# A change to a kernel

A Trainium2 kernel in Tile. Each change is traced through the code before it is run; then its result is given, and at the end why.

## The inputs

From the reference program:

~~~python
D_MODEL = 1024
BATCH = 1
SEQ = 256
DEPTH = 2
HEAD_DIM = 64
ROT_DIM = HEAD_DIM // 4
ROPE_THETA = 500000.0
BLOCK = 128
NORM_EPS = 1e-6
RWKV_HEADS = 6
RWKV_WIDTH = RWKV_HEADS * HEAD_DIM
DECAY_RANK = 64
ICL_RANK = 64
GN_EPS = 64e-5
DECAY_SCALE = math.exp(-0.5)
DSA_HEADS = 4
DSA_WIDTH = DSA_HEADS * HEAD_DIM
IDX_HEADS = 8
IDX_DIM = 32
IDX_ROT_DIM = IDX_DIM // 4
DSA_TOPK = 256
DIL_WINDOWS = (128, 512, 2048)
DIL_RATES = (1, 4, 16)
DIL_GROUPS = 3
DIL_HEADS_PER_GROUP = 2
DIL_HEADS = DIL_GROUPS * DIL_HEADS_PER_GROUP
DIL_WIDTH = DIL_HEADS * HEAD_DIM
MIX_WIDTH = RWKV_WIDTH + DSA_WIDTH + DIL_WIDTH
PLE_DIM = 256
RWKV_COLS = (RWKV_WIDTH, RWKV_WIDTH, RWKV_WIDTH, RWKV_WIDTH, DECAY_RANK, ICL_RANK)
RWKV_IN_WIDTH = 4 * RWKV_WIDTH + DECAY_RANK + ICL_RANK
DSA_COLS = (DSA_WIDTH, HEAD_DIM, HEAD_DIM, IDX_HEADS * IDX_DIM, IDX_DIM, IDX_HEADS, DSA_WIDTH)
DSA_IN_WIDTH = 2 * DSA_WIDTH + 2 * HEAD_DIM + IDX_HEADS * IDX_DIM + IDX_DIM + IDX_HEADS
def setup_inputs(seed=0):
    out = dict(first_inputs(seed))
    for name, value in second_inputs(seed + 1).items():
        if name != "x":
            out[name + "_2"] = value
    return out
def setup_inputs(seed=0):
    import zlib
    import numpy as np
    out = dict(_drawn_inputs(seed))
    spreads = {}
    factors = {'rwkv_w_up': 4.274,
     'rwkv_k_k': 6.485,
     'rwkv_k_a': 3.984,
     'rwkv_ln_g': 4.562,
     'rwkv_ln_b': 8.0,
     'ple_norm_g': 5.807,
     'attn_norm_2': 6.714,
     'ffn_norm_2': 2.727,
     'mem_norm_2': 8.0,
     'conv_b_2': 5.52,
     'a_gate_b_2': 8.0,
     'a_cmp_b1_2': 8.0,
     'a_cmp_b2_2': 8.0,
     'kv_norm_2': 7.92,
     'b_fgate_2': 5.691,
     'final_norm_2': 2.956}
    for name, (base, spread) in spreads.items():
        noise = np.random.default_rng([zlib.crc32(name.encode()), seed]).standard_normal(out[name].shape)
        drawn = base * np.exp(spread * noise) if base else spread * noise
        out[name] = __import__('jax').numpy.asarray(drawn.astype(out[name].dtype))
    for name, factor in factors.items():
        out[name] = (out[name] * factor).astype(out[name].dtype)
    return out
~~~

## The kernel

This version passes the check below. Parts that the changes do not touch are left out, as marked.

~~~python
# ... lines 1 to 5 stand in the diff
import concourse.tile as tile
from concourse import mybir
from concourse._compat import with_exitstack
F32 = mybir.dt.float32
F32R = mybir.dt.float32r
I32 = mybir.dt.int32
AF = mybir.ActivationFunctionType
ALU = mybir.AluOpType
AX = mybir.AxisListType
PSUM = bass.MemoryType.PSUM
DRAM = bass.MemoryType.DRAM
P = 128
S = 256
# ... lines 19 to 22 left out
BIG = 1e30
# ... lines 24 to 26 left out
DECAY = math.exp(-0.5)
RW_H = 6
RW_T = 3
RW_OFF_DSA = 1664
RW_OFF_DIL = 2600
CH = 64
# ... lines 33 to 36 left out
SLOT = 592
def _layout():
    widths = [
        ("ident", 128), ("amask", 128), ("bmask", 128), ("m16", 64), ("ind", 2),
        ("tri", 256), ("dil", 3 * 384), ("rope_s", 2 * 32), ("rope_i", 2 * 16), ("rope_f", 2 * 128), ("rope_c", 128),
# ... lines 42 to 48 left out
def _constants():
    lay, width = _layout()
    c = np.zeros((P, width), np.float32)
    def put(name, a):
        o, w = lay[name]
        a = np.asarray(a, np.float32)
        c[: a.shape[0], o:o + w] = a.reshape(a.shape[0], w)
    r = np.arange(P)
    q2 = np.arange(S).reshape(NT, P)
    put("ident", np.eye(P))
    tri = np.where(r[None, :] > r[:, None], BIG, 0.0)
    put("tri", np.concatenate([np.zeros((P, P)), tri], 1))
    def span(allowed):
        keep = [allowed(q2[t][:, None], np.arange(P * (t + 1))[None, :]) for t in range(NT)]
        return np.concatenate([np.where(k, 0.0, BIG) for k in keep], 1)
    dil = [
        span(lambda q, k: (k <= q) & (q - k <= 128)),
        span(lambda q, k: (k <= q) & ((q - k) % 4 == 0)),
        span(lambda q, k: (k <= q) & ((q - k) % 16 == 0)),
# ... lines 68 to 93 left out
class Ev:
    def __init__(self, n=1):
        self.n, self.at, self.parts = n, 0.0, []
    @property
    def t(self):
        return max((p.t for p in self.parts), default=self.at) if self.n <= 0 else math.inf
# ... lines 100 to 105 left out
RATE = {"DVE": (0.069, 1 / 960), "ACT": (0.045, 1 / 1140), "POOL": (0.15, 1 / 475), "DMA": (0.0, 128 * 4 / 360e3), "SP": (0.475, 0.0)}
FIFO = {"wraw", "whi", "wlo", "pt", "sm", "sv", "mn", "ls", "zs", "yv", "gth", "irs", "mh", "rs_y", "ss", "junk", "diag"}
class At:
# ... lines 109 to 111 left out
    def t(self):
        self.clock.settle()
        return max((o.end for o in self.ops), default=0.0) + self.lag
class Op:
    __slots__ = ("lane", "cost", "deps", "start", "end", "ready")
    def __init__(self, lane, cost, deps, end=math.inf):
        self.lane, self.cost, self.deps, self.end = lane, cost, deps, end
class Clock:
    PAST = 4.0
    def __init__(self):
        self.now, self.dirty, self.pending = 0.0, False, []
        self.free = {name: 0.0 for name in RATE}
        self.free["SP"] = 0.55
        self.used, self.last, self.owner, self.slots = {}, {}, {}, {}
# ... lines 126 to 132 left out
    def of_pool(self, pool):
        return [op for name in self.names.get(pool, ()) for op in self.last.get(name, {}).values()]
    def follows(self, pool, old):
        self.prior[pool] = self.of_pool(old)
    def gap(self, a, b):
        if a == b:
            return 0.0 if a == "PE" else 0.125
        if b == "DMA":
            return 0.65
        return {"DMA": 1.0}.get(a, self.reach if "PE" in (a, b) else 0.13)
    @staticmethod
    def region(ap):
        if ap.space == DRAM:
            return ap.name, 0, 1, 0, 1
        row = math.prod(ap.tensor.shape[1:])
        p0, f0 = divmod(ap.offset, row)
        return ap.name, p0, p0 + ap.ap[0][1], f0, f0 + 1 + sum((n - 1) * abs(s) for s, n in list(ap.ap)[1:])
    def before(self, reads, writes=(), lane=None):
        deps = []
        for ap in reads:
            if lane and lane != "PE" and ap.space == PSUM:
                deps += [op for other, op in self.last.get(ap.name, {}).items() if other not in (lane, "PE")]
        for aps, write in ((reads, False), (writes, True)):
            for ap in aps:
# ... lines 157 to 162 left out
                if write and name in self.owner and name not in self.used:
                    (key, bufs), live = self.owner[name], self.slots.setdefault(self.owner[name][0], [])
                    if len(live) == bufs:
                        deps += self.last[live.pop(0)].values()
                    live.append(name)
        return deps
    def mark(self, op, reads, writes):
        for aps, write in ((reads, False), (writes, True)):
            for ap in aps:
                name, p0, p1, f0, f1 = self.region(ap)
                self.last.setdefault(name, {})[op.lane] = op
# ... lines 174 to 179 left out
    def when(self, lane, ops):
        self.settle()
        return max((o.end + self.gap(o.lane, lane) for o in ops), default=0.0)
    def put(self, lane, cost, reads, writes, issuer=None):
        deps = self.before(reads, writes, lane)
        if issuer:
            first = Op(issuer, 0.475 if issuer == "SP" else 1.0, deps)
            self.pending.append(first)
            deps = [first]
        op = Op(lane, cost, deps)
        self.mark(op, reads, writes)
# ... lines 191 to 193 left out
    def settle(self):
# ... lines 195 to 197 left out
        free = dict(self.free)
        wait = {}
        ready = {name: [] for name in free}
        for i, op in enumerate(self.pending):
            op.end = math.inf
        left = {}
        def release(op, i):
            op.ready = max((d.end + self.gap(d.lane, op.lane) for d in op.deps), default=0.0)
            ready[op.lane].append((i, op))
        for i, op in enumerate(self.pending):
            n = 0
            for d in set(op.deps):
                if d.end == math.inf:
# ... lines 211 to 215 left out
        order = []
        while True:
            best = None
            for lane, ops in ready.items():
                f = free[lane]
                for j, (i, op) in enumerate(ops):
                    key = (max(f, op.ready), i)
                    if best is None or key < best[0]:
                        best = (key, lane, j)
            if best is None:
                break
            (start, _), lane, j = best
            _, op = ready[lane].pop(j)
            op.start, op.end = start, start + op.cost
            free[lane] = op.end
            order.append(op)
# ... lines 232 to 236 left out
        for op in order:
            if op.start < self.now - self.PAST:
                self.free[op.lane] = op.end
# ... lines 240 to 243 left out
class Stream:
# ... lines 245 to 247 left out
    def t(self):
        return self.when if isinstance(self.when, float) else self.when.t
class Flow:
    def __init__(self):
        self.t, self.free, self.lock, self.cur, self.clock = 0.0, {}, False, None, Clock()
        self.credit, self.turn, self.nth = 0, Ev(0), -1
        self.table = AF.Exp
        self.plan = Plan()
        self.quiet, self.issue, self.lanes, self.work = False, 0.0, [0.0] * 4, {}
    def note(self, lane, name, ins, issuer=None, func=None):
        reads, writes = ([x.bass_ap for x in xs_ if hasattr(x, "bass_ap")] for xs_ in (ins.ins, ins.outs))
        n = max(math.prod(x.shape[1:]) for x in reads + writes)
        fixed, rate = RATE[lane]
# ... lines 261 to 266 stand in the diff
                cost -= n * rate / 2
            cost += 0.06 * (len(reads) - {"tensor_scalar": 1, "scalar_tensor_tensor": 2}.get(name, len(reads)))
        elif lane == "ACT":
            table = {AF.Ln: AF.Ln, AF.Silu: AF.Silu, AF.Exp: AF.Exp, AF.Tanh: AF.Exp}.get(func, self.table)
# ... lines 271 to 276 stand in the diff
            dma = max(1.2 * cost, 0.04 / 16 * runs)
            node = self.plan.add(issuer, 0.45 if issuer == "SP" else 1.0, reads, writes, ins, issuer != "SP", dma)
        else:
            port = lane == "POOL"
# ... lines 281 to 287 stand in the diff
                    cost += 1.28
        self.clock.now = self.t
        op = self.clock.put(lane, cost, reads, writes, issuer)
        if self.cur is not None and not self.quiet:
            self.cur.ops.append(op)
    def product(self, ins, passes, out, st, mv):
        n, m = math.prod(mv.shape[1:]), math.prod(st.shape[1:])
        node = self.plan.add("PE", 0.0, (st, mv), (out,), ins)
        r0, r1, c0, c1 = (x // 32 for ap in (st, out) for x in (Clock.region(ap)[1], Clock.region(ap)[2] + 31))
# ... lines 297 to 308 stand in the diff
        t = start = max(self.issue, self.clock.when("PE", self.clock.before((st, mv), (out,))), *(self.lanes[i] for i in lanes))
        share = st.shape[0] / P
        left = cycles
        while left > 0:
            k = int(t / TICK + 1e-9)
            rate = 2400 if self.work.get(k - 1, 0) >= BUSY else 1200
            n = min(left, max((k + 1) * TICK - t, 1e-6) * rate)
            self.work[k] = self.work.get(k, 0) + n * share
            t += n / rate
            left -= n
        t += 0.0024
        self.issue = start + 0.02
        for i in lanes:
            self.lanes[i] = t
        self.t = max(self.t, t)
        self.clock.mark(Op("PE", t - start, (), t), (st, mv), (out,))
    def slack(self):
        k = int(self.t / TICK)
        return self.work.get(k, 0) + self.work.get(k - 1, 0) * (k + 1 - self.t / TICK) < LOW
    def need(self, *aps):
        at = At(self.clock, self.clock.before(aps), 0.2)
        if at.t > self.t:
            yield at
    def mine(self, lag=0.0):
        s = self.cur
        s.ops = [o for o in s.ops if o.deps or o.end > self.t]
        return At(self.clock, s.ops, PACE[self.nth][0] + lag)
    def set(self, ev):
        ev.n -= 1
        ev.parts.append(self.mine())
        ev.at = max(ev.at, self.t)
    def banks(self, table):
        before = At(self.clock, self.clock.of_pool("psum"), 0.2)
        self.free = {tag: [before] * n for tag, n in table.items()}
    @staticmethod
    def where(g):
        at = []
        while g is not None and getattr(g, "gi_frame", None) is not None:
            at.append(f"{g.gi_code.co_name}:{g.gi_frame.f_lineno}")
            g = g.gi_yieldfrom
        return at
    def run(self, *gens):
        self.nth += 1
        self.clock.reach = PACE[self.nth][1]
        live = [Stream(g) for g in gens]
        def step(i):
# ... lines 355 to 357 left out
            except StopIteration:
                live.pop(i)
                if s.parent is not None:
                    s.parent.ops += s.ops
                    s.parent.ev.n -= 1
                    s.parent.ev.at = self.t
# ... lines 364 to 385 left out
class Node:
    __slots__ = ("i", "lane", "cost", "ins", "port", "deps", "after", "tiles", "users", "table", "cells", "cycles", "share",
                 "mode", "wide", "dma", "left", "ready", "start", "end", "key", "rank")
    def __init__(self, i, lane, cost, ins):
        self.i, self.lane, self.cost, self.ins = i, lane, cost, ins
        self.port, self.deps, self.after, self.tiles, self.users = False, {}, set(), [], []
        self.table, self.cells, self.cycles, self.share, self.dma = None, (), 0, 0.0, 0.0
        self.mode, self.wide = None, False
class Kept:
    __slots__ = ("kind", "nth", "bank", "reads", "writes", "nodes", "open")
    def __init__(self, kind, nth, bank):
        self.kind, self.nth, self.bank = kind, nth, bank
        self.reads, self.writes, self.nodes, self.open = [], [], [], 0
class Plan:
    LANES = ("PE", "DVE", "ACT", "POOL", "SP", "JOIN")
    TABLES = {AF.Ln: "ln", AF.Silu: "silu", AF.Exp: "exp", AF.Tanh: "exp"}
    LOAD, SWITCH, RELOAD, STAY = 1.28, 0.095, 0.081, 1.0
    TAIL = {"PE": 0.165, "DVE": 0.085, "ACT": 0.135, "POOL": 0.06, "DMA": 1.65, "SP": 0.0}
    WAKE = {"PE": 0.055, "DVE": 0.037, "ACT": 0.037, "POOL": 0.09, "SP": 0.06}
    SPARE = {"wraw": 1.0, "whi": 2.0, "wlo": 2.0}
    def __init__(self):
        self.nodes, self.tiles, self.kinds, self.prior, self.pools = [], {}, {}, {}, {}
    def tile(self, name, kind, bufs, bank=False, pool=None):
        n = self.kinds.setdefault(kind, [0, bufs])
        self.tiles[name] = Kept(kind, n[0], bank)
        n[0] += 1
        if pool is not None:
            self.pools.setdefault(pool, []).append(name)
            self.tiles[name].writes += [(0, P, 0, 1 << 30, node) for node in self.prior.get(pool, ())]
    def follows(self, pool, old):
        join = Node(len(self.nodes), "JOIN", 0.0, None)
        join.deps = dict.fromkeys(n for name in self.pools.get(old, ()) for n in self.tiles[name].nodes)
        self.nodes.append(join)
        self.prior[pool] = [join]
    @staticmethod
    def lag(a, b):
        if a == "JOIN" or b == "JOIN":
            return 0.0
        if a == b == "PE":
            return 0.0
        return Plan.TAIL[a] + Plan.WAKE[b]
    def add(self, lane, cost, reads, writes, ins, port=False, dma=0.0):
        node = Node(len(self.nodes), lane, cost, ins)
        node.port, node.dma = port, dma
        self.nodes.append(node)
        seen = set()
        for aps, write in ((reads, False), (writes, True)):
            for ap in aps:
                name, p0, p1, f0, f1 = Clock.region(ap)
                tile = self.tiles.get(name)
                if tile is None:
                    tile = self.tiles[name] = Kept(None, 0, False)
                for q0, q1, g0, g1, other in tile.writes + (tile.reads if write or tile.bank else []):
                    if other is node:
                        continue
                    if q0 < p1 and p0 < q1 and g0 < f1 and f0 < g1 or tile.bank and other.lane != lane or other.lane == "JOIN":
                        node.deps[other] = None
                    elif tile.bank:
                        node.after.add(other)
                if name not in seen:
                    seen.add(name)
                    tile.nodes.append(node)
                    node.tiles.append(tile)
                at = tile.writes if write else tile.reads
                if write:
                    for have in (tile.writes, tile.reads):
                        have[:] = [u for u in have if not (p0 <= u[0] and u[1] <= p1 and f0 <= u[2] and u[3] <= f1)
                                   or tile.bank and u[4].lane != lane]
                at.append((p0, p1, f0, f1, node))
        return node
    def close(self):
        kinds = {}
        for tile in self.tiles.values():
            if tile.kind is not None and tile.nodes:
                kinds.setdefault(tile.kind, []).append(tile)
        self.firsts = {}
        for kind, tiles in kinds.items():
# ... lines 463 to 468 stand in the diff
            for d in node.deps:
                d.users.append(node)
            for d in node.after:
                d.users.append(node)
    def backward(self, rank):
        left, at = {}, {n: 0.0 for n in self.nodes}
        free = {lane: 0.0 for lane in (*self.LANES, "DMA")}
        heap = {lane: [] for lane in free}
        later = {lane: [] for lane in free}
        for n in self.nodes:
            left[n] = len(n.users)
            if not left[n]:
                heapq.heappush(later[n.lane], (0.0, -rank[n], n.i))
        done = 0
        ends = {}
        while done < len(self.nodes):
            best = None
            for lane in self.LANES:
# ... lines 487 to 490 left out
                if not heap[lane]:
                    if not later[lane]:
                        continue
                    t = later[lane][0][0]
                if best is None or t < best[0]:
                    best = (t, lane)
            t, lane = best
# ... lines 498 to 501 left out
            n = self.nodes[i]
            if n.dma:
                t = max(t, free["DMA"])
                free["DMA"] = t + n.dma
                free[lane] = max(free[lane], t) + n.cost
                end = t + n.dma + n.cost
            else:
                end = t + (n.cost if lane != "PE" else n.cycles / 2400.0 * (1.0 if len(n.cells) == 16 else 0.5) + 0.081 * n.wide)
                free[lane] = end
            ends[n] = end
            done += 1
            for d in n.after:
                at[d] = max(at[d], t)
                left[d] -= 1
                if not left[d]:
                    heapq.heappush(later[d.lane], (at[d], -rank[d], d.i))
            for d in n.deps:
                at[d] = max(at[d], end + self.lag(d.lane, lane) + (0.8 if d.dma else 0.0))
                left[d] -= 1
                if not left[d]:
                    heapq.heappush(later[d.lane], (at[d], -rank[d], d.i))
        return ends
    def forward(self, rank):
        free = {lane: 0.0 for lane in (*self.LANES, "DMA")}
        ready = {lane: [] for lane in self.LANES}
        later = {lane: [] for lane in self.LANES}
        left = {}
        begun = {kind: 0 for kind in self.by_kind}
        room = {kind: self.kinds[kind][1] for kind in self.by_kind}
# ... lines 531 to 537 stand in the diff
            left[n] = len(n.deps) + len(n.after)
            n.ready = 0.0
            if not left[n]:
                heapq.heappush(later[n.lane], (0.0, rank[n], n.i))
        for tile in self.tiles.values():
            tile.open = len(tile.nodes)
        now, done = 0.0, 0
        def stuck(n):
            for tile in n.tiles:
                if tile.kind is not None and tile not in began and (begun[tile.kind] != tile.nth or room[tile.kind] <= 0):
                    return tile.kind
            return None
        def wake(kind, t):
            for n in blocked[kind]:
                heapq.heappush(later[n.lane], (max(n.ready, t), rank[n], n.i))
            blocked[kind] = []
        total = len(self.nodes)
        while done < total:
            best = None
            for lane in self.LANES:
# ... lines 558 to 562 left out
                if not q:
                    if not l:
                        continue
                    t = l[0][0]
                if best is None or t < best[0]:
                    best = (t, lane)
            if releases and (best is None or releases[0][0] <= best[0]):
# ... lines 570 to 572 left out
                continue
            assert best is not None, f"{total - done} instructions wait for each other"
            t, lane = best
# ... lines 576 to 580 left out
            n = self.nodes[i]
            if lane == "PE" and last is not None and n.mode != last.mode:
                near = [x for x in heapq.nsmallest(24, q) if x[0] < rank[n] + self.STAY and self.nodes[x[1]].mode == last.mode
                        and stuck(self.nodes[x[1]]) is None]
                if near:
                    heapq.heappush(q, (rank[n], i))
                    q.remove(near[0])
                    heapq.heapify(q)
                    n = self.nodes[near[0][1]]
            kind = stuck(n)
            if kind is not None:
                blocked[kind].append(n)
                continue
# ... lines 594 to 600 left out
            if lane == "PE":
                t = max(t, *(cells[c] for c in n.cells))
                slow = 1 if work.get(int(t / TICK + 1e-9) - 1, 0) >= self.FULL else 2
                if last is not None and last.mode != n.mode:
                    t = max(t, max(cells) + self.SWITCH * slow)
                elif last is not None and last.wide and n.wide:
                    t = max(t, last.end + self.RELOAD * slow)
                start, last = t, n
                todo = n.cycles
                while todo > 0:
                    k = int(t / TICK + 1e-9)
                    rate = 2400 if work.get(k - 1, 0) >= self.FULL else 1200
                    m = min(todo, max((k + 1) * TICK - t, 1e-6) * rate)
                    work[k] = work.get(k, 0) + m * n.share
                    t += m / rate
                    todo -= m
                for c in n.cells:
                    cells[c] = t
                free["PE"] = max(start + 0.007, min(cells))
# ... lines 620 to 625 stand in the diff
                    end += self.LOAD
                free[lane] = end
                if n.port:
                    port = end
# ... lines 630 to 635 stand in the diff
            for u in n.users:
                u.ready = max(u.ready, start if n in u.after else end + self.lag("DMA" if n.dma else lane, u.lane) + 0.08 * n.wide)
                left[u] -= 1
                if not left[u]:
                    heapq.heappush(later[u.lane], (u.ready, rank[u], u.i))
            for tile in n.tiles:
                tile.open -= 1
# ... lines 643 to 666 stand in the diff
    def __getattr__(self, name):
        call = getattr(self.engine, name)
        def run(*args, **kw):
            ins = call(*args, **kw)
            if name == "dma_start":
                self.flow.note("DMA", name, ins.ins, self.lane)
            else:
                self.flow.note(self.lane, name, ins.ins, func=args[2] if name == "activation" else None)
            return ins
        return run
# ... lines 677 to 689 left out
def tile_hybrid_stack(ctx: ExitStack, tc: tile.TileContext, a, out):
    nc = tc.nc
    flow = Flow()
    V, A, G, Y = (Timed(flow, e, lane) for e, lane in ((nc.vector, "DVE"), (nc.scalar, "ACT"), (nc.gpsimd, "POOL"), (nc.sync, "SP")))
    lay, cw = _layout()
    cpool = ctx.enter_context(tc.tile_pool(name="cpool", bufs=1))
    wpool = ctx.enter_context(tc.tile_pool(name="wpool", bufs=1))
# ... lines 697 to 701 left out
    cuts = [0, P, lay["tri"][0], lay["rope_f"][0], cw]
# ... lines 703 to 708 left out
    gcols, at = [], {}
    def load_gains(names):
        n = sum(dict(NORMS)[name] for name in names) * KD
        rows = T([P, P], "row")
        o = 0
        for name in names:
            m = dict(NORMS)[name] * KD
            src = a[name] if len(a[name].shape) == 1 else a[name].rearrange("l d -> (l d)")
# ... lines 717 to 720 left out
        transpose(ps[:, 0:n], rows[0:n], ident[0:n, 0:n])
        cols = cpool.tile([P, n], F32, name=f"gcols_{names[0]}")
        copy(cols, ps[:, 0:n])
        give(tok)
        o = 0
        for name in names:
            for l in range(dict(NORMS)[name]):
                at[name, l] = cols[:, o:o + KD]
                o += KD
    def C(name):
        o, w = lay[name]
        i = max(j for j in range(4) if cuts[j] <= o)
        return cst[i][:, o - cuts[i]:o - cuts[i] + w]
    ident = C("ident")
    uid = [0]
    LO_ENG = (None, G)
    WBUFS, RBUFS = 6, 3
# ... lines 738 to 741 left out
    FG_SHARE = 3
# ... lines 743 to 753 left out
    FIRST = {"k4": 7, "k1": 12, "amask": 1, "v_d": 1, "prm": 2, "m8": 2, "irs": 2, "mn3": 2, "ls3": 2, "gmean": 2, "gvar": 2,
# ... lines 755 to 757 left out
    SECOND = {"zs": 3, "k2": 4, "pt": 3, "rope": 2, "sm": 5, "k4": 8, "k3": 6, "k1": 18}
# ... lines 759 to 762 left out
    def T(shape, tag, dt=F32):
        uid[0] += 1
        pools = [(apool, COMMON), *phase["pools"]]
        pool, bufs = next(((p, d[tag]) for p, d in pools if tag in d), (pools[-1][0], 1))
        x = pool.tile(shape, dt, tag=tag, name=f"{tag}_{uid[0]}", bufs=bufs)
        flow.clock.belongs(x.name, id(pool))
        flow.plan.tile(x.name, (id(pool), tag), bufs, pool=id(pool))
        if tag in FIFO:
            flow.clock.new(x.name, (id(pool), tag), bufs)
        return x
    def take(tag):
# ... lines 774 to 783 left out
        flow.plan.tile(ps.name, (len(phase["banks"]), tag), phase["banks"][tag], True, ("psum", len(phase["banks"])))
# ... lines 785 to 795 left out
    def give(tok):
        tok[0][tok[1]] = At(flow.clock, flow.clock.last[tok[2]].values(), 0.2)
    def matmul(out_, st, mv, start=True, stop=True):
        n = 1
        for d in mv.shape[1:]:
            n *= d
        m = math.prod(st.shape[1:])
        flow.tensor(n if mv.dtype != F32 and n >= 256 else 4 * (max(n, 64 + n // 2) if m > 64 else n), out_, st, mv)
        flow.product(nc.tensor.matmul(out_, st, mv, start=start, stop=stop).ins, 1 if mv.dtype != F32 else 2, out_, st, mv)
    def transpose(out_, x, idn=None):
        idn = ident if idn is None else idn
        flow.tensor(2 * x.shape[0], out_, x, idn)
        flow.product(nc.tensor.transpose(out_, x, idn).ins, 1, out_, x, idn)
    def tt(out_, x, y, op, eng=None):
        (eng or V).tensor_tensor(out_, x, y, op=op)
    def stt(out_, x, s, y, op0, op1):
        V.scalar_tensor_tensor(out_, x, s, y, op0=op0, op1=op1)
    def ts(out_, x, s1, s2, op0, op1=None, eng=None):
        if op1 is None:
            (eng or V).tensor_scalar(out_, x, s1, None, op0=op0)
        else:
            (eng or V).tensor_scalar(out_, x, s1, s2, op0=op0, op1=op1)
# ... lines 818 to 822 left out
    def copy(out_, x, scale=1.0):
        A.activation(out_, x, AF.Copy, scale=scale)
    def f32(ap):
        return ap.bitcast(F32)
    def bc(ap, shape):
        return ap.to_broadcast(shape)
    def rsqrt(v, n, tag):
# ... lines 830 to 832 left out
        ts(yi, v.bitcast(I32), -0.5, float(0x5F3759DF), ALU.mult, ALU.add)
        for _ in range(3):
# ... lines 835 to 854 left out
        def __init__(self, eng=None, after=(), plain=False):
            self.raws, self.blocks, self.eng, self.after, self.before, self.end = [], [], eng, after, None, Ev()
            self.prev, self.plain = None, plain
        def add(self, pieces, kt, n, k0=0):
            if self.plain:
                blocks = [Block(k0, kt, slice(0, n))]
            elif kt == 1:
                blocks = [Block(k0, 1, slice(c, c + 512)) for c in range(0, n, 512)]
            else:
                blocks = [Block(k0 + k, 2, slice(0, n)) for k in range(0, kt, 2)]
            self.raws.append((pieces, kt, n, k0, blocks))
            self.blocks += blocks
            return self
# ... lines 868 to 875 left out
    def loading(u):
# ... lines 877 to 880 left out
        u.before, flow.turn = flow.turn, u.end
        def fetch(pieces, kt, n, k0, blocks):
            uid[0] += 1
            raw = wpool.tile([P, RSLOT], F32, tag="wraw", name=f"wraw_{uid[0]}", bufs=RBUFS)
            flow.clock.new(raw.name, "wraw", RBUFS)
            flow.plan.tile(raw.name, "wraw", RBUFS)
# ... lines 887 to 894 left out
        while ahead:
# ... lines 896 to 898 left out
            for b in blocks:
# ... lines 900 to 907 left out
                hi = wpool.tile([P, SLOT], F32R, tag="whi", name=f"whi_{uid[0]}_{b.k0}_{b.cols.start}", bufs=WBUFS)
                lo = wpool.tile([P, SLOT], F32R, tag="wlo", name=f"wlo_{uid[0]}_{b.k0}_{b.cols.start}", bufs=WBUFS)
                for x, tag in ((hi, "whi"), (lo, "wlo")):
                    flow.clock.new(x.name, tag, WBUFS)
                    flow.plan.tile(x.name, tag, WBUFS)
# ... lines 913 to 921 left out
    class Chain:
        def __init__(self, loads):
            self.loads, self.ahead, self.then, self.last = iter(loads), None, None, None
        def begin(self):
# ... lines 926 to 951 left out
    def w_rows(w, ks, after=(), eng=None):
# ... lines 953 to 975 left out
    def proj_tm(outs, hT, u, n, after=None):
# ... lines 977 to 982 left out
        yield from proj(mm, NT, u, after=after)
# ... lines 984 to 992 left out
    def new_pair(shape, tag):
        return Pair(T(shape, tag, F32R), T(shape, tag, F32R))
    def put_pair(pair, idx, src, lo_eng=None):
        hi, lo = pair.hi[idx], pair.lo[idx]
        copy(hi, src)
        tt(lo, src, f32(hi), ALU.subtract, lo_eng)
# ... lines 999 to 1002 left out
    def hT_stack(tag="k4"):
        st = Stack()
        st.parts = [new_pair([P, 4, S], tag) for _ in range(2)]
# ... lines 1006 to 1030 left out
        for _ in range(3):
# ... lines 1032 to 1193 left out
    def rows(accs, yT, u, t, first, last, toks=None, x_ev=None, turns=True):
# ... lines 1195 to 1222 left out
    def first_params(l, rw, hT):
        if l == 0:
            yield hT.ev[0, KD - 1]
        st = T([34, P], "row")
# ... lines 1227 to 1229 left out
        at = {}
# ... lines 1231 to 1271 left out
        for _, tiles in ZTILES:
# ... lines 1273 to 1288 left out
    def spread(vals):
# ... lines 1290 to 1302 left out
    def rwkv_chain(l, rw, yT):
# ... lines 1304 to 1358 left out
        st = [T([P, 2, 2, S], "k4") for _ in range(RW_T)]
# ... lines 1360 to 1367 left out
        def gram(m):
# ... lines 1369 to 1372 left out
            for e in range(2):
                rows, c0 = halves(e), e * CH
                eng = G if e else V
# ... lines 1376 to 1411 left out
        ends = pp.rearrange("p m c t -> p (m c) t")[:, :, CH]
# ... lines 1413 to 1620 left out
        yield from proj_tm([b[0] for b in banks], hT, u, 296)
# ... lines 1622 to 1880 left out
    def mem_prep(l, mem, nr, after=None):
        if after is not None:
            yield after
        mem.T, mem.nr = hT_stack("mT"), nr
# ... lines 1885 to 1972 left out
    def compress(l, cps, kv, fold):
# ... lines 1974 to 2010 left out
        part = T([P, 256], "k1")
# ... lines 2012 to 2028 left out
    def nsa(l, hT, nr, yT, mem):
# ... lines 2030 to 2048 left out
        V.tensor_reduce(fold, ident.rearrange("p (c i) -> p i c", c=4), axis=AX.X, op=ALU.add)
        def keys(chain, b, kT, vt, n):
# ... lines 2051 to 2054 left out
            kr = T([P, NT, 2, HD], "k1")
            yield from nr.known()
            for t in range(NT):
                act(kr[:, t], outs[t][:, 0:P].rearrange("p (g d) -> p g d", g=2), AF.Identity, scale=nr.rs[t])
                act(vt[:, t], outs[t][:, P:256], AF.Identity, scale=nr.rs[t])
                if n > 256:
                    ts(gt[:, t], outs[t][:, 256:292], nr.rs[t], None, ALU.mult)
            for _, tok in banks:
                give(tok)
            if n > 256:
                tt(gt, gt, bc(gb.unsqueeze(1), [P, NT, 36]), ALU.add)
            for t in range(NT):
                rope(kr[:, t], 2, 32, rf[:, t])
            if n > 256:
                act(gt, gt, AF.Tanh, scale=0.5)
                ts(gt, gt, 0.5, 0.5, ALU.mult, ALU.add)
            krs[b] = (kr, kT)
        def turn_k(b):
# ... lines 2073 to 2076 left out
            copy(kT, ps[:, :S])
            give(tok)
            done(kv_ev)
        def turn_q(j, qr):
# ... lines 2081 to 2086 left out
            copy(qT[j], pq, -0.125)
# ... lines 2088 to 2112 left out
        def attend():
            yield kv_ev
            def group(i):
# ... lines 2116 to 2118 left out
                for b, (kT, v_) in enumerate(((ks, v_sl), (kw, v_wi))):
                    yield from attn([(q_[halves(g)], kT[halves(g)]) for g in range(2)], [v_[:, 0, halves(g)] for g in range(2)],
                                    [v_[:, 1, halves(g)] for g in range(2)], po, gates=[gv[:, :, 6 * g + i, 1 + b] for g in range(2)],
                                    first=b == 0, last=False)
                yield c_ev
                po, tok = po
                for g in range(2):
                    h = 6 * g + i
                    r = slice(32 * (h % 4), 32 * (h % 4) + 32)
# ... lines 2128 to 2134 left out
        def cmp_keys(cps):
# ... lines 2136 to 2143 left out
            rope(kd[:, 0:1], 1, 32, C("rope_c")[0:30])
            V.tensor_copy(kd[:, 1:2], kd[:, 0:1])
            G.memset(kc_, 0.0)
            yield WAIT
            ps, tok = yield from take("tp")
            transpose(ps[:, 0:30], kd.rearrange("p a d -> p (a d)"), ident[:30, :30])
            for g in range(2):
                copy(kc_[halves(g), 16 * g:16 * g + 15], ps[halves(g), 15 * g:15 * g + 15])
            give(tok)
            done(k_ev)
        def cmp_values(cps):
            hid, w2, b2 = yield from compress(l, cps[:, S:], 1, fold)
            hrep = T([P, 2, 2, 4, 32], "k2")
            G.memset(hrep, 0.0)
            for k in range(2):
                for g in range(2):
                    ts(hrep[:, k, g, :, 0:15], bc(hid[:, k, 15 * g:15 * g + 15].unsqueeze(1), [P, 4, 15]), 0.5, None, ALU.mult)
# ... lines 2161 to 2169 left out
        def cmp_part():
            u = yield from Chain([w_cols(w_in, (768, 256), eng=1)]).take()
# ... lines 2172 to 2175 left out
            tt(u, cps.rearrange("p (a n) -> p a n", a=2), bc(nr.wide.unsqueeze(1), [P, 2, S]), ALU.mult)
# ... lines 2177 to 2180 left out
        def cmp_attend():
# ... lines 2182 to 2184 left out
            cadd = C("cadd").rearrange("p (t n) -> p t n", t=2)
# ... lines 2186 to 2190 left out
            for t in range(NT):
                tt(cs_[:, t].rearrange("p (g h) n -> p g h n", g=2), pv_[:, t],
                   bc(cadd[:, t].unsqueeze(1).unsqueeze(1), [P, 2, 6, 16]), ALU.add)
# ... lines 2194 to 2197 left out
            tt(csf, csf, bc(cm.unsqueeze(2), [P, 24, 16]), ALU.subtract)
            act(cs_, cs_, AF.Exp, scale=-1.0)
            cmul = C("cmul").rearrange("p (t n) -> p t n", t=2)
            tt(cs_, cs_, bc(cmul.unsqueeze(2), [P, NT, 12, 16]), ALU.mult)
            V.tensor_reduce(cm, csf, axis=AX.X, op=ALU.add)
            ts(cm, cm, 1e-30, None, ALU.max)
# ... lines 2204 to 2206 left out
            G.memset(pcm, 0.0)
            tt(pcm.rearrange("p t h n -> p (t h) n")[:, :, 0:16], csf, bc(cm.unsqueeze(2), [P, 24, 16]), ALU.mult)
            yield WAIT
            for j in range(3):
                ps, tok = yield from take("tp")
                for t in range(NT):
                    transpose(ps[:, t * P:(t + 1) * P], pcm[:, t, 4 * j:4 * j + 4].rearrange("p h n -> p (h n)"))
                copy(pct[:, j], ps[:, :S])
                give(tok)
            yield v_ev
            done(c_ev)
        return [cmp_part(), attend(), mem_attn(mem, yT), dense()]
    def forget(l, hT, hTk, nr, yT, mem):
        kT, qT = ([t_[:, i] for t_ in [T([P, 3, S], "k3") for _ in range(2)] for i in range(3)] for _ in range(2))
        v = [T([P, 12, HD], "k3") for _ in range(NT)]
# ... lines 2222 to 2230 stand in the diff
        def values(chain, j, n):
            u = yield from chain.take()
            banks = yield from take_n(["pz"] * (NT if n > 256 else 1))
            outs = [b_[0] for b_ in banks] if n > 256 else [banks[0][0][:, t * S:(t + 1) * S] for t in range(NT)]
            yield from proj_tm(outs, hTk, u, n)
            yield from nr.known()
            for t in range(NT):
                if n > 256:
                    act(fg[:, t], outs[t][:, 256:268], AF.Identity, scale=nr.rs[t])
                act(v[t][:, 4 * j:4 * j + 4], outs[t][:, :256].rearrange("p (h d) -> p h d", d=HD), AF.Identity, scale=nr.rs[t])
            for _, tok in banks:
                give(tok)
# ... lines 2243 to 2249 left out
        def dense():
            chain = chains["forget", l]
            yield from values(chain, 2, 268)
# ... lines 2253 to 2256 left out
            for j in range(2):
                yield from fm(chain, kT, j, hTk)
                yield from fm(chain, qT, j, hT, -0.125)
                yield from values(chain, j, 256)
                done(unit[j])
            yield from mem_q(chain, hT, nr, mem)
        def decay():
            yield f_ev
            tt(fg, fg, bc(bf.unsqueeze(1), [P, NT, 12]), ALU.add)
# ... lines 2266 to 2268 left out
            ts(fa, fg, -1.0, None, ALU.mult)
            tt(fa, fa, fg, ALU.min)
            act(fe, fa, AF.Exp)
            ts(fu, fe, 1.0, None, ALU.add)
            ts(fa, fu, -1.0, None, ALU.add)
# ... lines 2274 to 2278 left out
            ts(fg, fg, 0.0, None, ALU.min)
            tt(fg, fg, fe, ALU.subtract)
            yield WAIT
            ps, tok = yield from take("tp")
            for t in range(NT):
                transpose(ps[0:12, t * P:(t + 1) * P], fg[:, t])
            lf = T([12, S], "k1")
            copy(lf, ps[0:12, :S])
            give(tok)
            dc = T([12, S], "k1")
# ... lines 2289 to 2295 stand in the diff
                transpose(ps[:, t * 16:t * 16 + 12], dc[:, t * P:(t + 1) * P], ident[:12, :12])
            copy(dq, ps[:, 0:32].rearrange("p (t h) -> p t h", t=2)[:, :, 0:12])
            give(tok)
            done(d_ev)
        def attend():
            yield d_ev
            def group(i):
                yield unit[i // 2]
                po = []
# ... lines 2305 to 2312 stand in the diff
                    give(tb)
                    cbs.append((cb[:, 0:P], cb[:, P:384]))
                yield from attn([(qT[i][halves(e)], kT[i][halves(e)]) for e in range(2)], [v[0][:, 2 * i + e] for e in range(2)],
                                [v[1][:, 2 * i + e] for e in range(2)], po, cbs)
                put_y(yT, i, po[0][:, :S])
                give(po[1])
            def lane(r):
                for j in (2, 0, 1):
                    yield from group(2 * j + r)
            yield [lane(0), lane(1)]
        return [decay(), attend(), mem_attn(mem, yT), dense()]
    def ffn(l, hT, nr, x_ev):
        NR = 4 * 44
        cp = T([P, NR], "convp")
        row = T([88, 2, P], "k1")
        G.dma_start(row[0:88, 0], a["conv_w_2"][l, 0:2].rearrange("w (n p) -> (w n) p", p=P))
        G.dma_start(row[0:44, 1], a["conv_w_2"][l, 2].rearrange("(n p) -> n p", p=P))
        G.dma_start(row[44:88, 1], a["conv_b_2"][l].rearrange("(n p) -> n p", p=P))
        yield WAIT
        ps, tok = yield from take("pz")
        for i in range(2):
            transpose(ps[:, 88 * i:88 * i + 88], row[:, i], ident[:88, :88])
        copy(cp, ps[:, :NR])
# ... lines 2336 to 2339 left out
        def down(p0, pair, last):
# ... lines 2341 to 2345 left out
            for t in range(NT):
                yield from rows(accs[t], pair, u, t, p0 == 0, last, *((toks[2 * t:2 * t + 2], x_ev, t == 0) if last else ()))
            u.done()
        for p0 in range(0, KF, 2):
# ... lines 2350 to 2356 left out
            for i in range(2):
# ... lines 2358 to 2370 left out
                stack_row(gT, p0 + i, gv, G)
# ... lines 2372 to 2381 left out
    def second_layer(l, mem, x_ev, mems, rs_m):
# ... lines 2383 to 2386 left out
        if l == 0:
            at["both"] = g12 = T([P, KD], "g12")
            tt(g12, at["final_norm_g", 0], at["attn_norm_2", 0], ALU.mult)
# ... lines 2390 to 2404 left out
    def plain_norm(g, x_ev):
        gb = load_gain(g.rearrange("(o n) -> o n", o=1))
        def one(t):
# ... lines 2408 to 2413 left out
            rs = newton(halved(s2), eng=V)
            for j in range(2):
                if j:
                    act(xg[j], xg[j], AF.Identity, scale=rs)
                else:
                    ts(xg[j], xg[j], rs, None, ALU.mult)
# ... lines 2420 to 2427 left out
    def swap():
# ... lines 2429 to 2431 left out
        phase["early"] = (mem_pool.enter_context(tc.tile_pool(name="early", bufs=1, side="right")), EARLY)
        for p_, _ in (phase["mem"], phase["early"]):
            flow.clock.follows(id(p_), id(phase["pools"][0][0]))
            flow.plan.follows(id(p_), id(phase["pools"][0][0]))
# ... lines 2436 to 2452 left out
    def ffn_loads(l):
        for p0 in range(0, KF + 2, 2):
            if p0 < KF:
                for c in range(2):
                    yield w_cols(a["w_up_2"][l], (D_FF * c + p0 * P, 256), eng=None if p0 + c else 1)
# ... lines 2458 to 2460 left out
    for l in range(2):
        chains["in", l] = Chain(rwkv_loads(l) + sparse_loads(l))
        chains["out", l] = Chain([w_rows(a["w_out"][l], ks, (), OP_SHARE) for ks in OUT_1])
        chains["ple", l] = Chain([w_cols(a[n][l], (256 * j, 256), eng=PL_SHARE) for n in ("ple_w_proj", "ple_w_gate") for j in range(4)])
# ... lines 2465 to 2469 left out
    chains["nsa", 0] = Chain([w_cols(a["a_w_in_2"][0], *ranges, eng=NS_SHARE) for ranges in cols])
    wk, wq = a["w_kv_shared_2"], a["b_w_in_2"][0]
    order = [(wk, 1280, 268, 1), (wk, 512, 256, FG_SHARE), (wq, 512, 256, FG_SHARE)]
    for j in range(2):
        order += [(w, c, 256, FG_SHARE) for w, c in ((wk, 256 * j), (wq, 256 * j), (wk, 768 + 256 * j))]
    order.append((wq, 768, 256, FG_SHARE))
    chains["forget", 1] = Chain([w_cols(w, (c, n), eng=eng) for w, c, n, eng in order])
    LINES = ((("in", 0), ("out", 0), ("ple", 0), ("in", 1), ("out", 1), ("ple", 1), ("mem_k", 0), ("mem_v", 0)),
             (("out2", 0), ("mem_k", 1), ("mem_v", 1), ("ffn", 0), ("forget", 1), ("out2", 1), ("ffn", 1)))
    for line in LINES:
        for k0, k1 in zip(line, line[1:]):
            chains[k0].then = chains[k1]
    with tc.tile_pool(name="first", bufs=1) as pool, tc.tile_pool(name="psum1", bufs=1, space=PSUM) as psum:
        right = rwkv_pool.enter_context(tc.tile_pool(name="rwkv", bufs=1, side="right"))
        phase.update(pools=[(right, RWKV), (pool, FIRST)], psum=psum, banks=BANKS_1,
                     norm=("sc", "tp", "po", "pr"), spread="pr",
# ... lines 2486 to 2490 left out
    with tc.tile_pool(name="second", bufs=1) as pool, tc.tile_pool(name="psum2", bufs=1, space=PSUM) as psum:
# ... lines 2492 to 2512 left out
def kernel(**inputs):
# ... lines 2514 to 2520 left out
    for name, arr in feed.items():
        arrays[f"in_{name}_dram"] = arr
        aps[name] = nc.dram_tensor(f"in_{name}_dram", arr.shape, mybir.dt.from_np(arr.dtype), kind="ExternalInput").ap()
# ... lines 2524 to 2528 left out
~~~

## The check

Each version is built for the chip and then run in the instruction-level simulator with its race detector on. The run must end, and the outputs must be finite and agree with the reference within bounds. A version can fail by a data race, a semaphore race, a deadlock, NaN or inf, wrong values, a read of memory that it has not written, or a refusal by the build. The simulator fills memory that was never written with NaN and refuses most reads of bytes that still belong to an earlier tile. Tile gives a tile its slot at its first write; tiles of one tag take their slots in the order in which the code first writes them, while other ready work may be reordered; a deadlock over slots is found when the kernel is built.

## Change 1, to the kernel above

~~~diff
--- before.py
+++ after.py
@@ -1,5 +1,6 @@
 import heapq
 import math
+import random
 from contextlib import ExitStack
 import numpy as np
 import concourse.bass as bass
@@ -261,6 +262,7 @@
         if lane == "DMA":
             n *= max(x.shape[0] for x in writes) / P
         cost = fixed + n * rate
+        extra = 0.1 if lane in ("DVE", "ACT") and writes[0].shape[0] == 64 else 0.0
         runs = max(math.prod(x.shape) // max(1, list(x.ap)[-1][1] if list(x.ap)[-1][0] == 1 else 1) for x in reads + writes)
         if lane == "DVE":
             if name == "tensor_scalar" and reads[0].space == writes[0].space != PSUM:
@@ -271,6 +273,7 @@
             late = table != self.table
             self.table = table
             cost += 0.13 * (len(writes) - 1) + 0.045 * (len(reads) - 1)
+            extra += 0.045 * (len(reads) - 1)
         elif lane == "POOL" and name == "tensor_scalar":
             cost += 0.09 * (len(reads) - 1)
         if lane == "DMA":
@@ -281,7 +284,7 @@
             if lane == "DVE" and n > 2:
                 big = [x for x in reads if x.space != PSUM and math.prod(x.shape[1:]) > 1]
                 port = len(big) > 1 or name in ("tensor_scalar", "tensor_copy") and len(big) == 1 and writes[0].space != PSUM
-            node = self.plan.add(lane, cost, reads, writes, ins, port)
+            node = self.plan.add(lane, cost + extra, reads, writes, ins, port)
             if lane == "ACT":
                 node.table = self.plan.TABLES.get(func)
                 if late:
@@ -297,12 +300,12 @@
         node.cells = tuple(4 * r + c for r in range(r0, r1) for c in range(c0, c1))
         node.mode = tuple(32 if x <= 32 else 64 if x <= 64 else 128 for x in (st.shape[0], m))
         if passes == 1 and mv.dtype != F32 and n >= 256:
-            node.cycles, work = n * 1.09, n
+            node.cycles, work = n * 1.1, n
         elif node.mode == (128, 128) and n <= 128:
             node.wide = True
             node.cycles, work = passes * 67 + (passes - 1) * 194, passes * 2 * n
         else:
-            node.cycles, work = passes * (2 * max(n, m) + 6), passes * 2 * n
+            node.cycles, work = passes * (2 * max(n, m if st.shape[0] > 64 or passes > 1 else m // 2) + 6), passes * 2 * n
         node.share = work / node.cycles * Plan.WORTH.get(node.mode, node.mode[0] / P)
     def tensor(self, cycles, out, st, mv):
         lanes = range(*(x // 32 for x in (self.clock.region(out)[1], self.clock.region(out)[2] + 31)))
@@ -463,6 +466,8 @@
             tiles.sort(key=lambda t: t.nodes[0].i)
             for i, tile in enumerate(tiles):
                 tile.nth = i
+                for n in tile.nodes[1:]:
+                    n.after.add(tile.nodes[0])
         self.by_kind = kinds
         for node in self.nodes:
             node.after -= node.deps.keys()
@@ -531,7 +536,7 @@
         blocked = {kind: [] for kind in self.by_kind}
         began = set()
         releases = []
-        port, cells, table, last = 0.0, [0.0] * 16, "exp", None
+        port, cells, table, last, landed = 0.0, [0.0] * 16, "exp", None, [0.0] * 8
         work, order = {}, {lane: [] for lane in self.LANES}
         when = {}
         for n in self.nodes:
@@ -620,6 +625,8 @@
                 end = t
             else:
                 start = max(t, port) if n.port else t
+                if lane == "SP":
+                    start = max(start, landed[-8] + self.TAIL["DMA"])
                 end = start + n.cost
                 if n.table is not None and n.table != table:
                     table = n.table
@@ -630,6 +637,8 @@
                 if n.dma:
                     begin = max(end + 0.8, free["DMA"])
                     free["DMA"] = end = begin + n.dma
+                    if lane == "SP":
+                        landed.append(end)
             n.start, n.end = start, end
             order[lane].append(n)
             done += 1
@@ -643,24 +652,35 @@
                 if not tile.open and tile.kind is not None:
                     heapq.heappush(releases, (max(x.end for x in tile.nodes) + self.SPARE.get(tile.kind, 0.1), id(tile), tile.kind))
         return max(n.end for n in self.nodes), order
+    def needed(self, at):
+        ends = self.backward(at)
+        top = max(ends.values())
+        return {n: top - e for n, e in ends.items()}
     def settle(self, tc):
         self.close()
-        best = None
-        rank = {n: n.i for n in self.nodes}
-        for _ in range(self.ROUNDS):
+        rank, best, chance = {n: float(n.i) for n in self.nodes}, None, random.Random(1)
+        for i in range(self.ROUNDS + self.TRIES):
             span, order = self.forward(rank)
             if best is None or span < best[0]:
-                best = (span, order)
-            ends = self.backward({n: n.end for n in self.nodes})
-            top = max(ends.values())
-            rank = {n: top - e for n, e in ends.items()}
+                at = {n: n.end for n in self.nodes}
+                best = (span, order, rank, at, self.needed(at))
+            if i < self.ROUNDS:
+                rank = self.needed({n: n.end for n in self.nodes})
+                continue
+            share, width = chance.choice((0.0, 0.3, 0.6, 1.0)), chance.choice((40.0, 150.0, 1200.0))
+            spread, lanes = chance.choice((0.5, 1.5, 4.0)), chance.choice((self.LANES, ("PE",), ("ACT", "DVE", "POOL")))
+            begin = chance.uniform(0.0, best[0])
+            rank = dict(best[2])
+            for n, t in best[3].items():
+                if begin <= t < begin + width and n.lane in lanes:
+                    rank[n] = (1 - share) * rank[n] + share * best[4][n] + chance.gauss(0.0, spread)
         best[1].pop("JOIN")
         for lane, nodes in best[1].items():
             for a, b in zip(nodes, nodes[1:]):
                 tc.add_manual_dep(b.ins, a.ins.name, mybir.DependencyInfo(mybir.DependencyClass.NoSync, mybir.DependencyReason.DATA),
                                   reason="order of the plan")
-    ROUNDS, FULL = 12, 3250
-    WORTH = {(128, 64): 0.8, (128, 32): 0.35, (32, 64): 0.2, (32, 32): 0.1}
+    ROUNDS, TRIES, FULL = 10, 110, 3050
+    WORTH = {(128, 64): 0.8, (128, 32): 0.45, (32, 64): 0.2, (32, 32): 0.1}
 class Timed:
     def __init__(self, flow, engine, lane):
         self.flow, self.engine, self.lane = flow, engine, lane
@@ -2222,9 +2242,11 @@
         fg = T([P, NT, 12], "fg")
         bf = T([P, 12], "bf")
         G.dma_start(bf, bc(a["b_fgate_2"].rearrange("(o n) -> o n", o=1), [P, 12]))
-        dcp = new_pair([12, S], "k1")
-        oh = T([12, 12], "oh", F32R)
-        copy(oh, ident[0:12, 0:12])
+        dcp = new_pair([P, S], "k1")
+        for part in (dcp.hi, dcp.lo):
+            ts(part, C("tri"), 0.0, None, ALU.mult, eng=G)
+        oh = T([P, 12], "oh", F32R)
+        copy(oh, ident[:, 0:12])
         dq = T([P, NT, 12], "dcq")
         unit = [Ev() for _ in range(3)]
         f_ev, d_ev = Ev(), Ev()
@@ -2289,7 +2311,7 @@
             ones = T([12, S], "k1")
             V.memset(ones, 1.0)
             V.tensor_tensor_scan(dc, ones, lf, initial=0.0, op0=ALU.mult, op1=ALU.add)
-            put_pair(dcp, (slice(None),), dc)
+            put_pair(dcp, (slice(0, 12),), dc)
             yield WAIT
             ps, tok = yield from take("tp")
             for t in range(NT):
@@ -2305,8 +2327,8 @@
                 cbs = []
                 for h in (2 * i, 2 * i + 1):
                     pb, tb = yield from take("pz")
-                    matmul(pb[:, :S], bc(oh[:, h:h + 1], [12, P]), dcp.hi, True, False)
-                    matmul(pb[:, :S], bc(oh[:, h:h + 1], [12, P]), dcp.lo, False, True)
+                    matmul(pb[:, :S], bc(oh[:, h:h + 1], [P, P]), dcp.hi, True, False)
+                    matmul(pb[:, :S], bc(oh[:, h:h + 1], [P, P]), dcp.lo, False, True)
                     cb = T([P, 384], "qr")
                     stt(cb[:, 0:P], pb[:, 0:P], dq[:, 0, h:h + 1], tri0, ALU.subtract, ALU.add)
                     stt(cb[:, P:384], pb[:, :S], dq[:, 1, h:h + 1], tri1, ALU.subtract, ALU.add)
~~~

### Trace

1. Hunks in order.
 - `import random`.
 - `note` gains `extra`, added only to the cost passed to `self.plan.add`.
 - `product` changes cycle estimates.
 - `close` adds `n.after.add(tile.nodes[0])` for later users of each kinded tile.
 - `forward` gets `landed`, delaying modelled SP starts.
 - `settle` gains `needed`, a random search of 110 more trials and new constants.
 - `forget`: `dcp` grows from [12, S] to [P, S] in tag `k1` and is zero-filled by GpSimd. `oh` grows to [P, 12], `put_pair` targets rows 0:12, and two matmuls contract over 128 rows.

2. `extra = 0.1 if lane in ("DVE", "ACT") and writes[0].shape[0] == 64 else 0.0`. Can `writes` be empty? For DMA and POOL the first test stops evaluation. Every visible DVE or ACT call names an output tile. `extra` is bound before the branches, so `extra += 0.045 * (len(reads) - 1)` has a value to add to. Only numbers of the plan change.

3. Cycle estimate: `m if st.shape[0] > 64 or passes > 1 else m // 2`. With n=64 and m=128 at K=12 it gives max(64, 64)=64, so 134 cycles. The value is always at least 6, so `work / node.cycles` cannot divide by zero. `WORTH` keeps its keys.

4. `close`: could the new edge make a cycle? `tile.nodes` is appended in `add`, once per node through `seen`, hence in rising `i`. For a tile with users 10, 14, 20 the edges are 14 after 10 and 20 after 10. `deps` and old `after` edges also point to earlier nodes. All edges go back in program order, so the graph stays acyclic. `node.after -= node.deps.keys()` runs afterwards, so a pair is never counted twice in `left`, and `users` receives each node once from either set. `backward` walks the same two sets, so its counts agree.

5. Does this edge suit Tile's slot rule? `stuck` begins a tile only when `begun[tile.kind] == tile.nth`, with `nth` sorted by `nodes[0].i`. Previously another user with a disjoint region could begin the tile in the plan. Now the plan begins it with its first access in code. The edge narrows the plan towards legal orders.

6. `landed = [0.0] * 8`, read as `landed[-8]`. First SP node: entry 0, value 0.0. After eight SP DMAs the list has 16 entries and `[-8]` is the first DMA's end, so the ninth waits for it. The list never gets shorter than 8. `self.TAIL["DMA"]` is 1.65. Each `forward` starts the list afresh. The delay can only move times and does not block a node.

7. `settle`: trial 0 uses `float(n.i)`; `best` becomes a five-tuple. Trials 0 to 9 set `rank = self.needed(...)`. Trial 10 runs that last rank and then perturbs. `rank = dict(best[2])` copies, so the stored best is not mutated. Trial 119 computes one unused rank. `best[3]` is a fresh dict of ends, so later trials that overwrite `n.end` do not alter it. `best[1].pop("JOIN")` still indexes the order. The seed is fixed.

8. Can a random rank reach `assert best is not None`, or later block the build? Take the lowest-numbered unfinished node. All its predecessors are done. Earlier tiles of its kinds have begun, because their first nodes have smaller numbers, and later ones have not, because `begun` forces order. Tiles with all users done release. So if the code order itself fits the slots, this node can run, whatever the rank; blocked nodes return through `wake`. The selected lane orders come from one complete schedule that respects data edges and slot counts. With allocation order per tag fixed, following each lane's order cannot exhaust slots which that schedule had. The edges are `NoSync` edges that fix the order per lane; Tile still derives data waits itself, so a new order removes no data dependency. Same-engine pairs and PSUM bank pairs thus stay covered.

9. Does the longer search matter for time? Forward runs go from 12 to 120; `needed` runs backward ten times plus once per improvement. That is build time in Python. No limit is printed, and nothing suggests non-termination.

10. `dcp = new_pair([P, S], "k1")`. Bytes per partition: 256 x 4 = 1024, the same as [12, 256], and `part = T([P, 256], "k1")` elsewhere has that shape. No growth. `oh` is 48 bytes per partition before and after.

11. `ts(part, C("tri"), 0.0, None, ALU.mult, eng=G)`. `tri` has width 256, matching `part`. Its contents are 0.0 and 1e30, both finite in fp32, so the product is 0.0 and no NaN arises. `put("tri", ...)` supplies 128 rows. `C` resolves through `cuts`: offset equals `cuts[2]`, so i=2 and slice 0:256, in `cpool`. GpSimd reads and writes SBUF only, which is legal. The output dtype is F32R, an SBUF write like the ones `put_pair` makes through `tt(lo, ...)`, so the matmul sees a float32r-typed producer.

12. The first write of both `dcp` tiles moves from `decay` to the head of `forget`. Does `k1` run out? The two slots of 18 are held from there to the last `attend` group. Nothing in the filling waits on a later `k1` tile, and `forget` itself adds `lf`, `dc` and `ones`, three more. Other live `k1` users around this point are in left-out lines, so a full count cannot be formed. By slot count alone, the zero fill could delay others only if all 18 were live; the 5 counted here leave 13. A remaining uncertainty, not a finding.

13. `put_pair(dcp, (slice(0, 12),), dc)`: hi[0:12] and lo[0:12] are [12, 256], equal to `dc`. `copy(hi, src)` on ScalarE overwrites rows GpSimd zeroed; the overlap is a write-after-write that Tile tracks. The `tt` reads `f32(hi)` for those 12 rows only. Rows 12 to 127 keep zero.

14. `copy(oh, ident[:, 0:12])`: rows 0 to 11 are the identity, rows 12 to 127 zero. For h=5 the stationary is `bc(oh[:, 5:6], [P, P])`, 128 x 128, one nonzero row, 5. Moving `dcp.hi` is [128, 256]. Output `pb[:, :S]` has 128 partitions and 256 columns, 1 KiB, within one bank. The sum is dc[5] hi + lo, plus 116 products of 0 x 0. h=0 and h=11 act alike. Start flags remain True then False, in TensorE program order, on the same region.

15. Are all 128 rows written before the first matmul? Rows 0:12 by `put_pair`, the rest by the fill; both precede in code, and `attend` starts at `yield d_ev`. The transposes still read `dc`, untouched.

16. Weighing: no fault found. The riskiest new access is the read of rows 12 to 127 of `dcp.hi` and `dcp.lo`, closed by `ts(part, C("tri"), 0.0, None, ALU.mult, eng=G)` together with zeros in `oh`. What remains is slot pressure in `k1` from the earlier first write and the changed plan, either of which would show as a deadlock at build. The forecast is that the version passes.

Verdict before the run: it passes the check (chance of passing: 87 in 100).

### Result

The version passed the check. It also gave the right result on a Trainium2 chip.

## Why change 1 passed

A near version deadlocked:

~~~text
DeadlockException: Deadlock detected!
Tile wraw_536_3721 (needed by I-3722, InstDMACopy from kernel.py::688) is waiting for a slot of tag 'wraw' of pool 'wpool' (bufs=3); all of that tag's slots are held by wraw_518_3536, wraw_529_3639, wraw_530_3642.
If the tiles on a line above must be live at the same time, raise bufs= for their tag or give some of them another tag.
  line 2545, in kernel: with _tile.TileContext(nc, schedule_with_timeline_sim=True) as tc:
~~~

From that version to this one:

~~~diff
--- before.py
+++ after.py
@@ -467,4 +467,6 @@
             for i, tile in enumerate(tiles):
                 tile.nth = i
+                for n in tile.nodes[1:]:
+                    n.after.add(tile.nodes[0])
         self.by_kind = kinds
         for node in self.nodes:
~~~

The plan is where this version could most easily break. `settle` runs 109 randomly perturbed ranks (the 110th is never run) and fixes each lane's order with `tc.add_manual_dep`. In `forward`, `stuck` checks only that a tile's kind has reached `tile.nth` and has room; it does not check which user opens the tile. Without another edge, any user whose region is disjoint from the first user's could open it in the plan.

The line that keeps this right is `n.after.add(tile.nodes[0])`. Every later user of a slotted tile now waits, in the plan, for the first user in code order, on whatever lane. The added edges point backward in program order, so they form no cycle.

The near version lacks only that loop. Its message shows the build stuck: `wraw_536_3721`, needed by the DMA I-3722, finds all three `wraw` slots held by `wraw_518_3536`, `wraw_529_3639` and `wraw_530_3642`. The exception is Tile's, so the plan's own assert had let a complete schedule through. Likely a later user of some slotted tile was planned before that tile's first user; the message does not name the pair.

The deciding rule comes from the stated check: a slot is given at the first write, and tiles of one tag are first written in code order.

The trace in hindsight. The forecast was right, but its reasons close the slot risk only partly. Step 5 reached the deciding line, yet spoke only of "narrows the plan towards legal orders", and step 16 ranked `dcp` first.

Step 8's "cannot exhaust slots which that schedule had" was a guess: the near version also had a complete plan and still deadlocked, so the claim needs step 5's edge, which step 8 does not cite.

Step 14 is false in "plus 116 products of 0 x 0" as the whole remainder: each matmul has 128 products per output, 1 selected, 11 of zero with other `dc` rows, and 116 of zero with zero.

Step 12 rested on left-out `k1` users; the pass settles that doubt for this build, and the stated chip run gave right values.

To carry over. When a planner fixes instruction order over slotted tiles, check that it makes each tile's first user in code order also the first in the plan; a complete plan that counts free slots is not enough by itself.
